# A change to a kernel

A Trainium2 kernel in raw Bass. Each change is traced through the code before it is run; then its result is given, and at the end why.

## The inputs

From the reference program:

~~~python
D_MODEL = 2048
BATCH = 1
SEQ = 256
DEPTH = 1
CHUNK = 64
N_META = 16
Q_BLOCK = 128
N_BRANCH = 2
BRANCH_WIDTH = D_MODEL // 2
HD_A = 128
H_A = BRANCH_WIDTH // HD_A
KV_A = H_A // 2
ROT_A = HD_A // 4
H_IDX = D_MODEL // 128
D_IDX = 64
ROT_IDX = D_IDX // 4
TOPK_MAX = 256
DK_B = 128
H_B = BRANCH_WIDTH // DK_B
DV_B = BRANCH_WIDTH // H_B
ROPE_THETA = 500000.0
EPS = 1e-6
SPLIT_SIZES = (H_A * HD_A, KV_A * HD_A, KV_A * HD_A, BRANCH_WIDTH,
               H_IDX * D_IDX, D_IDX, H_IDX,
               H_B * DK_B, H_B * DK_B, H_B * DV_B, BRANCH_WIDTH,
               N_BRANCH * D_MODEL)
N_IN = sum(SPLIT_SIZES)
GRID_W = 64
CTX_LEN = 256
D_MIX = D_MODEL
HEAD_DIM = 128
NA_WIDTH = D_MIX // 2
NA_HEADS = NA_WIDTH // HEAD_DIM
NA_KH = 8
NA_KW = 16
FN_WIDTH = D_MIX // 4
FN_GROUPS = 4
FN_GROUP_DIM = FN_WIDTH // FN_GROUPS
HY_WIDTH = D_MIX - NA_WIDTH - FN_WIDTH
HY_ORDER = 2
HY_BANDS = 16
HY_EMB = 1 + 2 * HY_BANDS
HY_FILTER_HIDDEN = 64
HY_FAST_DECAY = 0.3
def setup_inputs(seed=0):
    out = dict(first_inputs(seed))
    for name, value in second_inputs(seed + 1).items():
        if name != "x":
            out[name + "_2"] = value
    return out
def setup_inputs(seed=0):
    import zlib
    import numpy as np
    out = dict(_drawn_inputs(seed))
    spreads = {}
    factors = {'hgrn_lb_logits': 8.0,
     'norm_g': 4.465,
     'q_norm_g': 8.0,
     'k_norm_g': 8.0,
     'idx_k_norm_g': 8.0,
     'hgrn_out_norm_g': 21.387,
     'norm1_g_2': 39.354,
     'norm2_g_2': 38.294,
     'na_rpb_2': 200.0,
     'hy_conv_b_2': 200.0,
     'hy_b1_2': 8.0,
     'hy_b2_2': 8.0,
     'hy_freq_2': 8.0,
     'hy_bias_2': 37.088,
     'mix_norm_g_2': 200.0,
     'ffn_conv_b_2': 54.655,
     'final_norm_g_2': 20.584}
    for name, (base, spread) in spreads.items():
        noise = np.random.default_rng([zlib.crc32(name.encode()), seed]).standard_normal(out[name].shape)
        drawn = base * np.exp(spread * noise) if base else spread * noise
        out[name] = jnp.asarray(drawn.astype(out[name].dtype))
    for name, factor in factors.items():
        out[name] = (out[name] * factor).astype(out[name].dtype)
    return out
~~~

## The kernel

This version passes the check below. Parts that the changes do not touch are left out, as marked.

~~~python
import concourse.bass as bass
from concourse import mybir
from contextlib import ExitStack
import numpy as np
D = 2048
KT = D // 128
SEQ = 256
META = 16
T = META + SEQ
TOPK = 64
EPS = 1e-6
NEG = -1e30
GONE = -3e38
UC = 256
UW = KT * UC
HW = UW // 2
C_QA, C_KA, C_VA, C_ZA, C_QI, C_KI = 0, 1024, 1536, 2048, 3072, 4096
C_WI, C_QB, C_FB, C_IB, C_ZB, C_G = 4160, 4176, 5200, 6224, 7248, 8272
V_ADAB, V_NG, V_N1 = 0, 96, 112
V_N2, V_C, V_CC, V_HCW, V_HCB, V_MIX = 128, 144, 160, 176, 212, 224
# ... lines 21 to 28 left out
U0, KIND, NUNITS = {}, {}, 0
UKIND = []
for _n, _k, _c in PHASES:
    U0[_n] = NUNITS
    KIND[_n] = _k
    NUNITS += _c
# ... lines 35 to 41 stand in the diff
def evacuated(u, p):
    return (u - p) // 2 + 1 if u >= p else 0
def program(nc, A, out):
# ... lines 45 to 49 left out
    with ctx:
# ... lines 51 to 53 left out
        def S(name):
            if name not in sems:
                sems[name] = ctx.enter_context(nc.semaphore(name))
            return sems[name]
        raw = [sb(f"raw{i}", [128, UW]) for i in range(2)]
# ... lines 59 to 62 left out
        ada = sb("ada", [128, 8192])
        arena = sb("arena", [128, 21300])
        ident = sb("ident", [128, 128])
        mean1 = sb("mean1", [128, 128])
        cols = sb("cols", [128, V_END])
# ... lines 68 to 70 left out
        small = sb("small", [128, 128])
        modL = sb("modL", [128, 96])
        modC = sb("modC", [128, 32])
        gains = sb("gains", [128, 48])
        silc = sb("silc", [128, 32])
        ps = [ctx.enter_context(nc.psum_tensor(f"ps{i}", [128, 512], F32)) for i in range(8)]
# ... lines 77 to 80 left out
        def RA(a, *shape):
            n = int(np.prod(shape))
            v = ada[:, a:a + n]
            return v.rearrange("p (a b) -> p a b", a=shape[0]) if len(shape) == 2 else v
# ... lines 85 to 90 left out
        projC = R(9408, 3, 1536)
        oT = R(14016, 16 * 256)
# ... lines 93 to 95 left out
        perm = R(18960, 2, 128)
# ... lines 97 to 105 stand in the diff
        vc = R(14336, 2, 1024)
        xs1 = R(4096, 2, D)
        fhT = R(4096, 16 * 256)
        qkT = R(4096, 16 * 256)
        v2 = R(8192, 2, 1024)
# ... lines 111 to 113 left out
        y2a = R(16384, 2, 1024)
# ... lines 115 to 134 left out
        L2, P2, PT2 = RA(3072, 2, 512), RA(4096, 2, 512), RA(5120, 2, 512)
# ... lines 136 to 142 left out
        w_in = A["w_in"].rearrange("l (kt p) n -> p (l kt) n", p=128)
        w_br = A["w_branch"].rearrange("l b (kt p) n -> p (l b kt) n", p=128)
        w_o = A["w_out"].rearrange("l (kt p) n -> p (l kt) n", p=128)
# ... lines 146 to 152 left out
        w_ada = A["ada_w_2"].rearrange("l (kt p) n -> p (l kt) n", p=128)
        w_in2 = A["w_in_2"].rearrange("l (kt p) n -> p (l kt) n", p=128)
# ... lines 155 to 165 left out
        def units(eng, n, body):
            if n >= 4:
                with eng.Fori(0, n // 2) as j:
                    for i in range(2):
                        body(j * 2, i)
                if n % 2:
                    body(n - 1, 0)
            else:
                for i in range(n):
                    body(0, i)
        def stream(eng, split, name, evac, last=False):
            u0, n = U0[name], NU[name]
            def step(base, i):
                split(u0, base, i + 1, KIND[name])
                evac(base, i)
            m = n - 1
            if m >= 4:
                with eng.Fori(0, m // 2) as j:
                    for i in range(2):
                        step(j * 2, i)
                if m % 2:
                    step(m - 1, 0)
            else:
                for k in range(m):
                    step(0, k)
            if not last:
                split(u0 + n, 0, 0, UKIND[u0 + n])
            evac(n - 1 - (n - 1) % 2, (n - 1) % 2)
# ... lines 194 to 213 left out
        def _(sp):
# ... lines 215 to 232 left out
            def load(src, kind, u0, base, i, c):
                p = (u0 + i) % 2
                if u0 + i >= 2:
                    sp.wait_ge(S("split_lo"), base * 2 + 2 * (u0 + i) - 2)
                dst = raw[p][:, :].rearrange("p (kt n) -> p kt n", n=UC)
                sp.dma_start(dst, src[:, :, bass.ds(c, UC)]).then_inc(S(f"loaded{p}"), 16)
# ... lines 239 to 247 left out
            sp.wait_ge(S("split_lo"), 2 * u - 2)
            kv = raw[u % 2][:, :].rearrange("p (kt n) -> p kt n", n=UC)
            for d, c, n in ((0, C_KI, 64), (64, C_KI, 64), (128, C_WI, 16)):
                sp.dma_start(kv[:, :, d:d + n], w_in[:, :, c:c + n]).then_inc(S(f"loaded{u % 2}"), 16)
            for u, n, c0 in ((U0["B"], 2, C_KA), (U0["B"] + 2, 4, C_FB), (U0["C"], 2, C_VA), (U0["C"] + 2, 4, C_IB)):
                units(sp, n, lambda b, i: load(w_in, "Tx", u, b, i, b * UC + (c0 + UC * i)))
# ... lines 254 to 294 stand in the diff
            for dst, src in ((kF, A["k_F"]), (kG, A["k_G"]), (w3[0:64, :], A["hy_w3_2"].rearrange("a k n -> (a k) n")),
# ... lines 296 to 301 left out
                sp.dma_start(dst, src).then_inc(S("fh_in"), 16)
# ... lines 303 to 309 left out
            for rq in range(2):
                for h in range(8):
                    src = bass.AP(rpb.tensor, h * 465 + (5 - rq) * 31 + 15 - 63, [[1, 64], [31, 6], [1, 64]])
# ... lines 313 to 324 left out
            def down(name, c):
                def one(b, i):
                    p = (U0[name] + i) % 2
                    sp.wait_ge(S("split_lo"), b * 2 + 2 * (U0[name] + i) - 2)
                    sp.dma_start(rx(raw[p][:, :], 4), w_dn[:, bass.ds(b * 4 + 4 * i, 4), 1024 * c:1024 * c + 1024])\
                        .then_inc(S(f"loaded{p}"), 16)
# ... lines 331 to 336 left out
            sp.wait_ge(S("out"), 32)
# ... lines 338 to 350 stand in the diff
            def own(name):
                own_n[name] = own_n.get(name, 0) + 1
                act.wait_ge(S(name), own_n[name])
# ... lines 354 to 413 left out
                def f(base, i):
                    p = (U0[name] + i) % 2
                    for h in range(2):
                        act.wait_ge(S("mm_half"), base * 2 + (2 * (U0[name] + i) + h + 1))
                        c = nc.scalar.activation(dst[:, bass.ds(base * (2 * n) + (dst0 + (2 * i + h) * n), n)],
                                                 ps[2 * p + h][:, 0:n], ACT.Copy)
                    c.then_inc(S(f"gemm_free{p}"), 1)
# ... lines 421 to 469 left out
            P = RA(3072 + 544, 2, T)
            L = RA(3072, 2, T)
            PT = RA(4224, 2, 384)
            for a in range(16):
                act.wait_ge(S("at_max"), a + 1)
                if a >= 2:
                    act.wait_ge(S("at_tp"), a - 1)
                nc.scalar.activation(P[:, a % 2, :], L[:, a % 2, :], ACT.Exp, bias=small[:, 8 + a % 2:9 + a % 2],
                                     accum_out=small[:, 10 + a % 2:11 + a % 2]).then_inc(S("at_exp"), 1)
                own("at_exp")
                for b in ([a - 1] if a >= 1 else []) + ([a] if a == 15 else []):
# ... lines 481 to 488 stand in the diff
            own("hg_q")
# ... lines 490 to 493 left out
            nc.scalar.activation(small[:, 16:32], small[:, 16:32], ACT.Exp).then_inc(S("lb_exp"), 1)
# ... lines 495 to 498 left out
            E = R(0, 2048)
# ... lines 500 to 536 left out
            copy_planes(1, R(4096, 4096), lambda q: (wait_evacs(act, U0["E"] + 7), act.wait_ge(S("mm_half"), 2 * U0["F"])))
            nothing = lambda base, i: None
            stream(act, hi, "F", nothing)
            def ev_N(dst, name, dst0=0):
                def f(base, i):
                    p = (U0[name] + i) % 2
                    act.wait_ge(S("mm_half"), base * 2 + (2 * (U0[name] + i) + 2))
                    for t in range(2):
                        c = nc.scalar.activation(dst[:, t, bass.ds(base * UC + (dst0 + UC * i), UC)], ps[2 * p + t][:, 0:UC], ACT.Copy)
                    c.then_inc(S(f"gemm_free{p}"), 1)
                return f
# ... lines 548 to 554 stand in the diff
            wait_evacs(act, U0["F"] + 7)
            for t in range(2):
                rms(5 + t, x1[:, t, :], 128, D, scr2)
            planes(2, lambda kt: gains[:, kt:kt + 1], lambda kt: modL[:, kt:kt + 1], 256)
            stream(act, hi, "I1", ev_T(fhT, "I1", 256))
            wait_evacs(act, U0["I1"] + 7)
# ... lines 561 to 586 left out
            stream(act, hi, "I2", ev_T(qkT, "I2", 256))
            stream(act, hi, "J", ev_N(v2, "J"))
            def pt2(b):
# ... lines 590 to 596 stand in the diff
                if a >= 2:
                    act.wait_ge(S("na_tp"), a - 1)
                    act.wait_ge(S("na_inv"), a - 1)
                nc.scalar.activation(P2[:, a % 2, :], L2[:, a % 2, :], ACT.Exp, bias=small[:, 8 + a % 2:9 + a % 2],
                                     accum_out=small[:, 10 + a % 2:11 + a % 2]).then_inc(S("na_exp"), 1)
# ... lines 602 to 605 left out
            act.wait_ge(S("na_out"), 16)
# ... lines 607 to 641 left out
        def _(dve):
            own_n = {}
            def own(name):
                own_n[name] = own_n.get(name, 0) + 1
                dve.wait_ge(S(name), own_n[name])
            n_chain = [0]
            def chain(ins):
                n_chain[0] += 1
# ... lines 650 to 656 stand in the diff
                p = (u0 + i) % 2
                if kind == "DN":
                    dve.wait_ge(S("dn_hi"), base + (u0 + i - U0["M0"] + 1))
                    v.tensor_tensor(plo[:, 4 * p:4 * p + 4, 0:256], rx(actT[:, bass.ds(base * 1024 + 1024 * i, 1024)], 4),
                                    phi[:, 4 * p:4 * p + 4, 0:256].bitcast(F32), ALU.subtract).then_inc(S("dn_lo"), 1)
                for h in range(2):
                    dve.wait_ge(S("split_hi"), base * 2 + (2 * (u0 + i) + h + 1))
                    v.tensor_tensor(sview(kind, wlo[h], h), wview(kind, raw[p], h),
                                    sview(kind, whi[h], h).bitcast(F32), ALU.subtract).then_inc(S("split_lo"), 1)
# ... lines 666 to 676 left out
            def copy_planes(s, src):
                for q in range(4):
                    dve.wait_ge(S("cp_hi"), 4 * s + q + 1)
                    v.tensor_tensor(plo[:, 4 * q:4 * q + 4, 0:256], rx(src[:, 1024 * q:1024 * q + 1024], 4),
                                    phi[:, 4 * q:4 * q + 4, 0:256].bitcast(F32), ALU.subtract).then_inc(S("cp_lo"), 1)
# ... lines 682 to 686 left out
            none = lambda base, i: None
# ... lines 688 to 693 stand in the diff
            rt = RA(2048, 2, 512)
# ... lines 695 to 720 left out
            for qt in range(2):
                for h in range(16):
# ... lines 723 to 726 left out
                    v.scalar_tensor_tensor(sc, rl[:, s % 2, :], wi[:, qt, h:h + 1], adm[:, qt, :] if h == 0 else sc,
                                           ALU.mult, ALU.add).then_inc(S("ix_acc"), 1)
                    own("ix_acc")
                dve.wait_ge(S("ix_acc"), 16 * qt + 16)
                for _r in range(TOPK // 8):
                    chain(v.max(m8, sc))
# ... lines 733 to 738 stand in the diff
            dve.wait_ge(S("sel"), 2)
# ... lines 740 to 746 stand in the diff
                if a >= 2:
                    dve.wait_ge(S("at_exp"), a - 1)
                chain(v.scalar_tensor_tensor(L[:, a % 2, :], ps[4 + a % 2][:, 0:T], scale, selb[:, a // 8, :], ALU.mult, ALU.add))
                v.reduce_max(small[:, 8 + a % 2:9 + a % 2], L[:, a % 2, :], AX, negate=True).then_inc(S("at_max"), 1)
                own("at_max")
            def norm_p(a):
                dve.wait_ge(S("at_exp"), a + 1)
                chain(v.reciprocal(small[:, 12:13], small[:, 10 + a % 2:11 + a % 2]))
                v.tensor_scalar(P[:, a % 2, :], P[:, a % 2, :], small[:, 12:13], None, ALU.mult).then_inc(S("at_norm"), 1)
                own("at_norm")
            for a in range(16):
# ... lines 758 to 768 stand in the diff
            v.tensor_tensor(small[:, 24:32], l1, small[:, 40:48], ALU.subtract).then_inc(S("lb_diff"), 1)
# ... lines 770 to 782 left out
            G = R(0, 8, T)
            rst = R(3200, T)
            bx = RA(6144, 2048)
# ... lines 786 to 795 left out
            Qt, Kt, attn = RA(0, 2048), RA(2048, 2048), RA(4096, 2048)
            E = R(0, 2048)
            lvl = R(2176, 8, 128).bitcast(I32)
            chain(v.memset(attn, 0.0))
# ... lines 800 to 832 stand in the diff
            v.tensor_tensor(KD[:, :, 0:META], bm3, bm3[:, :, META - 1:META].to_broadcast([128, 8, META]), ALU.subtract)
            v.tensor_tensor(KD[:, :, META:144], bx3[:, :, 0:128], bx3[:, :, 127:128].to_broadcast([128, 8, 128]), ALU.subtract)\
# ... lines 835 to 840 left out
            v.tensor_tensor(Qt, q, E, ALU.mult).then_inc(S("q_in"), 1)
# ... lines 842 to 845 left out
            for h in range(8):
                dve.wait_ge(S("kd_mm"), h + 1)
                chain(v.tensor_copy(S1[:, h, :], ps[6 + h % 2][:, 0:128]))
                v.scalar_tensor_tensor(S2[:, h, :], S1[:, h, :], rx(E, 8)[:, h, 127:128], ps[6 + h % 2][:, 128:256],
                                       ALU.mult, ALU.add).then_inc(S("state"), 1)
                own("state")
            for g in range(4):
                dve.wait_ge(S("hg_root"), g + 1)
                w = slice(2048 + 512 * g, 2560 + 512 * g)
                chain(v.reciprocal(RA(4096 + 512 * g, 512), RA(2048 + 512 * g, 512)))
# ... lines 856 to 902 stand in the diff
                w = slice(1024 * c, 1024 * c + 1024)
                v.tensor_tensor(oT[:, w], oT[:, w], gz[:, w], ALU.mult).then_inc(S("y_done"), 1)
# ... lines 905 to 907 left out
            def merge(base, i):
                p = (U0["E"] + i) % 2
                for h in range(2):
                    dve.wait_ge(S("mm_half"), base * 2 + (2 * (U0["E"] + i) + h + 1))
                    ga = gz[:, bass.ds(base * 512 + (4096 + 256 * (2 * i + h)), 256)]
                    gb = gz[:, bass.ds(base * 512 + (8192 + 256 * (2 * i + h)), 256)]
                    v.tensor_tensor(ga, ga, ps[2 * p + h][:, 0:256], ALU.mult)
                    v.tensor_tensor(gb, gb, ps[2 * p + h][:, 256:512], ALU.mult).then_inc(S("gated"), 1)
# ... lines 916 to 924 stand in the diff
            def resid(base, i):
                p = (U0["F"] + i) % 2
                dve.wait_ge(S("mm_half"), base * 2 + (2 * (U0["F"] + i) + 2))
                for t in range(2):
# ... lines 929 to 945 stand in the diff
            stream(dve, lo, "I1", none)
# ... lines 947 to 1032 left out
            def na_logits(a):
                qt, h = a // 8, a % 8
# ... lines 1035 to 1038 left out
                chain(v.scalar_tensor_tensor(rx(L2[:, a % 2, 0:256], 4), rx(ps[4 + a % 2][:, 0:256], 4), scale, U[:, e0:e0 + 4, :], ALU.mult, ALU.add))
                chain(v.tensor_scalar(L2[:, a % 2, 256:512], ps[4 + a % 2][:, 256:512], scale, None, ALU.mult))
                v.reduce_max(small[:, 8 + a % 2:9 + a % 2], L2[:, a % 2, :], AX, negate=True).then_inc(S("na_max"), 1)
# ... lines 1042 to 1064 stand in the diff
                    if n >= 2:
                        dve.wait_ge(S("sp_mm"), n - 1)
# ... lines 1067 to 1130 left out
        def _(pe):
# ... lines 1132 to 1192 left out
            def phase(name, c0):
                units(pe, NU[name], lambda b, i: unit(KIND[name], c0, U0[name], b, i))
            def down(name, c):
                def one(b, i, first=False, final=False):
                    unit("DN", c, U0[name], b, i, first, final)
                one(0, 0, first=True)
                with pe.Fori(0, 4) as j:
                    for i in range(2):
# ... lines 1201 to 1214 stand in the diff
                        pe.wait_ge(S("pl_tmp"), 16 * s + kt - 3)
# ... lines 1216 to 1222 left out
            for t, (c0, n) in enumerate(VEC_TILES):
                nc.tensor.transpose(ps[4 + t][:, 0:n], vecs[0:n, t, :], ident[0:n, 0:n]).then_inc(S("vec_tp"), 1)
# ... lines 1225 to 1228 left out
            phase("A", META)
            phase("K", META)
# ... lines 1231 to 1236 stand in the diff
            def turn(c):
# ... lines 1238 to 1243 left out
            for c in range(13):
                if c < NNORM:
# ... lines 1246 to 1248 left out
                        pe.wait_ge(S("nk_root"), c - 1)
# ... lines 1250 to 1255 stand in the diff
                qt, h = s // 16, s % 16
                r = slice(64 * (h % 2), 64 * (h % 2) + 64)
                if s >= 4:
# ... lines 1259 to 1264 stand in the diff
            PT = RA(4224, 2, 384)
            def qk(a):
                qt, h = a // 8, a % 8
                if a >= 2:
# ... lines 1269 to 1296 stand in the diff
                    pe.wait_ge(S("lv_qk"), l + 1)
                for g in range(4):
                    if l >= 1:
                        pe.wait_ge(S("lv_sel"), 4 * (l - 1) + g + 1)
                    c, h0 = g % 2, 4 * (g // 2)
                    for h in range(h0, h0 + 4):
                        w = slice(256 * h + 128 * c, 256 * h + 128 * c + 128)
                        kk = Kt[:, w] if l < 7 else f[:, T * h + META + 128 * c:T * h + META + 128 * c + 128]
# ... lines 1305 to 1312 stand in the diff
                if h >= 2:
                    pe.wait_ge(S("kd_t"), h - 1)
                nc.tensor.transpose(ps[4 + h % 2][0:META, 0:128], KD[:, h, 0:META], ident[:, :])
                nc.tensor.transpose(ps[4 + h % 2][:, 128:256], KD[:, h, META:144], ident[:, :]).then_inc(S("kd_tp"), 1)
# ... lines 1317 to 1329 left out
            for g in range(4):
                for h in (2 * g, 2 * g + 1):
                    for c in range(2):
# ... lines 1333 to 1336 left out
                        mm(o, (S2 if c else S1)[:, h, :], Qt[:, 256 * h + 128 * c:256 * h + 128 * c + 128], start=False, stop=True)\
                            .then_inc(S("hg_mm"), 1)
# ... lines 1339 to 1353 stand in the diff
            pe.wait_ge(S("mod_set"), 5)
            planes(1, rows(ctxr))
# ... lines 1356 to 1362 stand in the diff
            pe.wait_ge(S("pl_lo"), 48)
            phase("I1", 0)
            for j in range(12):
# ... lines 1366 to 1369 left out
                nc.tensor.transpose(ps[4 + j % 4][:, 128:256], cv[:, j % 2, 128:256], ident[:, :]).then_inc(S("hy_tp"), 1)
# ... lines 1371 to 1421 left out
            def qk2(a):
                qt, h = a // 8, a % 8
# ... lines 1424 to 1429 left out
            for c in range(6):
                if c >= 4:
# ... lines 1432 to 1456 stand in the diff
                    mm(ps[4 + j // 4][:, 128 * (j % 4):128 * (j % 4) + 128], mean1[:, :], diag[:, j % 2, :], start=True, stop=True)\
                        .then_inc(S("sp_mm"), 1)
            pe.wait_ge(S("na_out"), 16)
# ... lines 1460 to 1474 left out
def constants():
# ... lines 1476 to 1515 left out
    F = np.concatenate([c, s], 1)
    K["k_F"] = np.ascontiguousarray(F.reshape(2, 128, 512).transpose(1, 0, 2)).astype(f)
    G = 2 * F.T / 512
# ... lines 1519 to 1569 left out
~~~

## The check

Each version is built for the chip and then run in the instruction-level simulator with its race detector on. The run must end, and the outputs must be finite and agree with the reference within bounds. A version can fail by a data race, a semaphore race, a deadlock, NaN or inf, wrong values, a read of memory that it has not written, or a refusal by the build. The simulator fills memory that was never written with NaN and refuses most reads of bytes that still belong to an earlier tile.

## Change 1, to the kernel above

~~~diff
--- before.py
+++ after.py
@@ -35,7 +35,8 @@
     UKIND += [_k] * _c
 NU = {n: c for n, _, c in PHASES}
 DMAS = [3 if k == "K" else 1 for k in UKIND]
-LOADS = [sum(DMAS[v] for v in range(u % 2, u + 1, 2)) for u in range(NUNITS)]
+ADA_UNITS = 48
+LOADS = [sum(DMAS[v] for v in range(u % 2, u + 1, 2)) + (ADA_UNITS // 2 if u > U0["D0"] else 0) for u in range(NUNITS)]
 FF = 5632
 SECTIONS = 6
 SH1, SC1, G1, SH2, SC2, G2 = range(SECTIONS)
@@ -97,9 +98,6 @@
         rope = R(19216, 4, T)
         gz = R(0, 48 * 256)
         x1 = R(0, 2, D)
-        ada_slot = [RA(0, D), RA(D, D)]
-        acc = [RA(2 * D, D), RA(3 * D, D)]
-        ACC = [0, 0, 0, 1, 0, 1]
         ctxr = R(8192, 2, D)
         scr2 = R(16384, D)
         kcT = R(12288, 8 * 256)
@@ -254,41 +252,41 @@
                 if u == U0["C"]:
                     adm = RA(0, 2, T)
                     sp.dma_start(adm, A["k_adm"]).then_inc(S("adm_in"), 16)
-            def load_ada(sec, kt0, base, i):
-                for a in range(2):
-                    n0 = 16 * sec + kt0 + 2 * i + a
-                    if n0 >= 2:
-                        sp.wait_ge(S("ada_acc"), base * 2 + n0)
-                    sp.dma_start(ada_slot[a].unsqueeze(1), w_ada[:, bass.ds(base * 2 + (kt0 + 2 * i + a), 1), D * sec:D * sec + D])\
-                        .then_inc(S(f"ada_in{a}"), 16)
-            for i in range(2):
-                load(w_in, "Tx", U0["D0"], 0, i, C_ZA + UC * i)
+            def load_ada(base, i):
+                if isinstance(base, int) and base == 0:
+                    sp.wait_ge(S("split_lo"), 2 * U0["D0"] + 2 * i)
+                else:
+                    sp.wait_ge(S("ada_mm"), base * 2 + (2 * i - 2))
+                sec, kp = (base + i) // 8, (base + i) % 8
+                sp.dma_start(raw[i][:, :].rearrange("p (kt n) -> p kt n", n=D), w_ada[:, 2 * kp:2 * kp + 2, D * sec:D * sec + D])\
+                    .then_inc(S(f"loaded{i}"), 16)
+            load(w_in, "Tx", U0["D0"], 0, 0, C_ZA)
+            for k in range(0, 22, 2):
+                for i in range(2):
+                    load_ada(k, i)
             sp.wait_ge(S("att_out"), 16)
             sp.dma_start(R(2176, 8 * 128).bitcast(I32), A["k_lvl"]).then_inc(S("hg_in"), 16)
             sp.dma_start(R(3200, T), A["k_rst"]).then_inc(S("hg_in"), 16)
-            sp.wait_ge(S("hg_done"), 4)
-            for i in range(2):
-                load_ada(0, 0, 0, i)
-            for i in range(2, 8):
+            for k in range(22, ADA_UNITS, 2):
+                for i in range(2):
+                    load_ada(k, i)
+            sp.wait_ge(S("ada_mm"), 2 * ADA_UNITS)
+            for i in range(1, 8):
                 load(w_in, "Tx", U0["D0"], 0, i, (C_ZA if i < 4 else C_ZB - 4 * UC) + UC * i)
-                load_ada(0, 0, 0, i)
-            def phase(src, name, c0, sec=None, kt0=0):
-                def one(b, i):
-                    load(src, "", U0[name], b, i, b * UC + (c0 + UC * i))
-                    if sec is not None:
-                        load_ada(sec, kt0, b, i)
-                units(sp, NU[name], one)
-            phase(w_in, "D1", C_G, 1)
-            phase(w_in, "D2", C_G + 2048, 2)
-            phase(w_br, "E", 0, 3)
+            def phase(src, name, c0):
+                units(sp, NU[name], lambda b, i: load(src, "", U0[name], b, i, b * UC + (c0 + UC * i)))
+            phase(w_in, "D1", C_G)
+            phase(w_in, "D2", C_G + 2048)
+            phase(w_br, "E", 0)
             sp.wait_ge(S("y_done"), 4)
             sp.dma_start(x1, A["x"].rearrange("b (t p) n -> p (b t) n", p=128)).then_inc(S("x_again"), 16)
-            phase(w_o, "F", 0, 4)
+            phase(w_o, "F", 0)
             wait_evacs(sp, U0["E"] + 7)
             sp.dma_start(ctxr, A["ctx_2"].rearrange("b (t p) n -> p (b t) n", p=128)).then_inc(S("ctx_in"), 16)
-            phase(w_in2, "G", 1024, 5)
-            phase(w_in2, "H", 2048, 5, 8)
-            units(sp, 2, lambda b, i: load(w_in2, "", U0["I1"], b, i, b * UC + (3072 + UC * i)))
+            phase(w_in2, "G", 1024)
+            phase(w_in2, "H", 2048)
+            for i in range(2):
+                load(w_in2, "", U0["I1"], 0, i, 3072 + UC * i)
             sp.wait_ge(S("pl_tp"), 16 * 3)
             def row(v):
                 return v.rearrange("a (b n) -> (a b) n", b=1)
@@ -338,13 +336,6 @@
         @block.gpsimd
         def _(pool):
             nc.gpsimd.memset(mean1[:, :], 1.0 / 128).then_inc(S("mean1_set"), 1)
-            pool.wait_ge(S("hg_done"), 4)
-            for a in range(2):
-                nc.gpsimd.memset(acc[a], 0.0).then_inc(S("acc_zero"), 1)
-            for sec in range(4):
-                pool.wait_ge(S("ada_red"), sec + 1)
-                for a in ((0, 1) if sec < 2 else (ACC[sec],)):
-                    nc.gpsimd.memset(acc[a], 0.0).then_inc(S("acc_zero"), 1)
         @block.scalar
         def _(act):
             own_n = {}
@@ -481,8 +472,8 @@
                     act.wait_ge(S("at_tp"), b + 1)
                     if b >= 2:
                         act.wait_ge(S("at_pv"), b - 1)
-                    nc.scalar.activation(PT[0:META, b % 2, 0:128], ps[6][0:META, 0:128], ACT.Copy)
-                    nc.scalar.activation(PT[:, b % 2, 128:384], ps[6][:, 128:384], ACT.Copy).then_inc(S("at_pt"), 1)
+                    nc.scalar.activation(PT[0:META, b % 2, 0:128], ps[6 + b % 2][0:META, 0:128], ACT.Copy)
+                    nc.scalar.activation(PT[:, b % 2, 128:384], ps[6 + b % 2][:, 128:384], ACT.Copy).then_inc(S("at_pt"), 1)
                     own("at_pt")
             act.wait_ge(S("att_out"), 16)
             nc.scalar.activation(projA[:, 4096:6144], projA[:, 4096:6144], ACT.Silu).then_inc(S("hg_q"), 1)
@@ -548,7 +539,7 @@
             act.wait_ge(S("ctx_in"), 16)
             for t in range(2):
                 rms(3 + t, ctxr[:, t, :], 128, D, scr2)
-            act.wait_ge(S("gains_set"), 2)
+            act.wait_ge(S("gains_set"), 3)
             planes(1, lambda kt: gains[:, 16 + kt:17 + kt], lambda kt: modC[:, kt:kt + 1], 256)
             stream(act, hi, "G", ev_T(kcT, "G", 256))
             stream(act, hi, "H", ev_N(vc, "H"))
@@ -590,7 +581,7 @@
                 act.wait_ge(S("na_tp"), b + 1)
                 if b >= 2:
                     act.wait_ge(S("na_pv"), b - 1)
-                nc.scalar.activation(PT2[:, b % 2, :], ps[6][:, :], ACT.Copy).then_inc(S("na_pt"), 1)
+                nc.scalar.activation(PT2[:, b % 2, :], ps[6 + b % 2][:, :], ACT.Copy).then_inc(S("na_pt"), 1)
                 own("na_pt")
             for a in range(16):
                 act.wait_ge(S("na_max"), a + 1)
@@ -650,7 +641,6 @@
                 ins.then_inc(S("dve_chain"), 1)
                 dve.wait_ge(S("dve_chain"), n_chain[0])
             v = nc.vector
-            v.memset(small[:, 1:2], 1.0).then_inc(S("ada_acc"), 1)
             v.memset(small[:, 0:1], EPS).then_inc(S("eps_set"), 1)
             own("eps_set")
             def lo(u0, base, i, kind):
@@ -688,6 +678,16 @@
             lo(0, 0, 0, "Tx")
             for ph in ("A", "K", "B", "C"):
                 stream(dve, lo, ph, none)
+            def modulation(sec):
+                dve.wait_ge(S("ada_mm"), 16 * (sec + 1))
+                w = slice(16 * sec, 16 * sec + 16)
+                o = ps[2 + sec % 2][:, 0:32].rearrange("p (j two) -> p j two", two=2)
+                b = cols[:, V_ADAB + 16 * sec:V_ADAB + 16 * sec + 16]
+                if sec < 2:
+                    v.tensor_tensor(modC[:, w], o[:, :, 1], b, ALU.add).then_inc(S("modc_set"), 1)
+                    own("modc_set")
+                v.tensor_tensor(modL[:, w], o[:, :, 0], b, ALU.add).then_inc(S("mod_set"), 1)
+                own("mod_set")
             wait_evacs(dve, U0["D0"] - 1)
             dve.wait_ge(S("rope_in"), 32)
             dve.wait_ge(S("idxk_in"), 32)
@@ -733,6 +733,7 @@
                     chain(v.match_replace(sc, m8, sc, GONE))
                 v.tensor_scalar(selb[:, qt, :], sc, GONE / 1.5, NEG, ALU.is_gt, ALU.mult).then_inc(S("sel"), 1)
                 own("sel")
+            modulation(0)
             L = RA(3072, 2, T)
             P = RA(3072 + 544, 2, T)
             scale = 128 ** -0.5
@@ -740,7 +741,7 @@
             def att_out(a):
                 qt, h = a // 8, a % 8
                 dve.wait_ge(S("at_pv"), a + 1)
-                v.tensor_copy(oT[:, 256 * h + 128 * qt:256 * h + 128 * qt + 128], ps[7][:, 0:128]).then_inc(S("att_out"), 1)
+                v.tensor_copy(oT[:, 256 * h + 128 * qt:256 * h + 128 * qt + 128], ps[a % 2][:, 0:128]).then_inc(S("att_out"), 1)
                 own("att_out")
             def logits(a):
                 dve.wait_ge(S("at_qk"), a + 1)
@@ -758,11 +759,14 @@
                 logits(a)
                 if a >= 1:
                     norm_p(a - 1)
-                if a >= 2:
-                    att_out(a - 2)
+                if a >= 3:
+                    att_out(a - 3)
+                if a == 8:
+                    modulation(1)
             norm_p(15)
-            att_out(14)
-            att_out(15)
+            for a in (13, 14, 15):
+                att_out(a)
+            modulation(2)
             l0, l1 = cols[:, V_LB:V_LB + 8], cols[:, V_LB + 8:V_LB + 16]
             chain(v.tensor_tensor(small[:, 40:48], l0, l1, ALU.max))
             chain(v.tensor_tensor(small[:, 16:24], l0, small[:, 40:48], ALU.subtract))
@@ -800,33 +804,38 @@
             chain(v.memset(Qt, 0.0))
             chain(v.memset(Kt, 0.0))
             dve.wait_ge(S("hg_q"), 1)
+            def halves(t, m):
+                return t.rearrange("p (n two m) -> p n two m", two=2, m=m)
+            def distances(l):
+                m = 64 >> l
+                bv, ev = halves(bx, m), halves(E, m)
+                anc = bv[:, :, 0, m - 1:m].to_broadcast([128, 2048 // (2 * m), m])
+                v.tensor_tensor(ev[:, :, 1, :], bv[:, :, 1, :], anc, ALU.subtract)
+                v.tensor_tensor(ev[:, :, 0, :], anc, bv[:, :, 0, :], ALU.subtract).then_inc(S("lv_diff"), 1)
+            distances(0)
             for l in range(8):
-                m = 64 >> l
                 if l < 7:
-                    nb = 256 // (2 * m)
-                    bv = bx.rearrange("p (n two m) -> p n two m", two=2, m=m)
-                    ev = E.rearrange("p (n two m) -> p n two m", two=2, m=m)
-                    anc = bv[:, :, 0, m - 1:m].to_broadcast([128, 8 * nb, m])
-                    v.tensor_tensor(ev[:, :, 1, :], bv[:, :, 1, :], anc, ALU.subtract)
-                    v.tensor_tensor(ev[:, :, 0, :], anc, bv[:, :, 0, :], ALU.subtract).then_inc(S("lv_diff"), 1)
-                    own("lv_diff")
+                    m = 64 >> l
                     dve.wait_ge(S("lv_exp"), l + 1)
                     if l >= 1:
                         dve.wait_ge(S("lv_mm"), 4 * l)
-                    qv = q.rearrange("p (n two m) -> p n two m", two=2, m=m)
-                    Qv = Qt.rearrange("p (n two m) -> p n two m", two=2, m=m)
                     Kv = Kt.rearrange("p (h n two m) -> p h n two m", h=8, two=2, m=m)
                     kv = kx.rearrange("p h (n two m) -> p h n two m", two=2, m=m)
                     e4 = E.rearrange("p (h n two m) -> p h n two m", h=8, two=2, m=m)
-                    v.tensor_tensor(Qv[:, :, 1, :], qv[:, :, 1, :], ev[:, :, 1, :], ALU.mult)
+                    v.tensor_tensor(halves(Qt, m)[:, :, 1, :], halves(q, m)[:, :, 1, :], halves(E, m)[:, :, 1, :], ALU.mult)
                     v.tensor_tensor(Kv[:, :, :, 0, :], kv[:, :, :, 0, :], e4[:, :, :, 0, :], ALU.mult).then_inc(S("lv_qk"), 1)
                     own("lv_qk")
+                    if l < 6:
+                        distances(l + 1)
                 for g in range(4):
                     dve.wait_ge(S("lv_mm"), 4 * l + g + 1)
                     at = rx(attn[:, 512 * g:512 * g + 512], 4)
                     v.copy_predicated(at, lvl[:, l, :].unsqueeze(1).to_broadcast([128, 4, 128]), rx(ps[4 + g][:, :], 4))\
                         .then_inc(S("lv_sel"), 1)
-                    own("lv_sel")
+                    if g == 3:
+                        dve.wait_ge(S("lv_sel"), 4 * l + 4)
+                if l == 4:
+                    modulation(3)
             KD = RA(2048, 8, 144)
             bm3, bx3 = rx(bm, 8), rx(bx, 8)
             dve.wait_ge(S("lv_mm"), 32)
@@ -856,47 +865,14 @@
                 v.scalar_tensor_tensor(oT[:, w], oT[:, w], cols[:, V_ON:V_ON + 1], RA(4096 + 512 * g, 512),
                                        ALU.mult, ALU.mult).then_inc(S("hg_done"), 1)
                 own("hg_done")
-            def ada_step(sec, kt0=0):
-                def f(base, i):
-                    for a in range(2):
-                        n0 = 16 * sec + kt0 + 2 * i + a
-                        k = base * 2 + (kt0 + 2 * i + a)
-                        dve.wait_ge(S(f"ada_in{a}"), base * 16 + 16 * ((n0 - a) // 2 + 1))
-                        dve.wait_ge(S("ada_acc"), base * 2 + (n0 + 1))
-                        if sec < 2:
-                            v.scalar_tensor_tensor(acc[1], ada_slot[a], silc[:, bass.ds(k + 16, 1)], acc[1], ALU.mult, ALU.add)
-                        v.scalar_tensor_tensor(acc[ACC[sec]], ada_slot[a], silc[:, bass.ds(k, 1)], acc[ACC[sec]], ALU.mult, ALU.add)\
-                            .then_inc(S("ada_acc"), 1)
-                return f
-            def both(f, g):
-                def r(base, i):
-                    f(base, i)
-                    g(base, i)
-                return r
-            ZEROED = [2, 4, 6, 6, 7, 8]
-            def modulation(sec):
-                dve.wait_ge(S("ada_red"), sec + 1)
-                w = slice(16 * sec, 16 * sec + 16)
-                if sec < 2:
-                    v.tensor_tensor(modC[:, w], ps[5][:, 0:16], cols[:, V_ADAB + 16 * sec:V_ADAB + 16 * sec + 16], ALU.add)
-                v.tensor_tensor(modL[:, w], ps[4][:, 0:16], cols[:, V_ADAB + 16 * sec:V_ADAB + 16 * sec + 16], ALU.add)\
-                    .then_inc(S("mod_set"), 1)
-                own("mod_set")
-            dve.wait_ge(S("silc_set"), 1)
-            dve.wait_ge(S("acc_zero"), ZEROED[0])
-            stream(dve, lo, "D0", ada_step(0))
-            modulation(0)
-            dve.wait_ge(S("acc_zero"), ZEROED[1])
-            stream(dve, lo, "D1", ada_step(1))
-            modulation(1)
-            v.scalar_tensor_tensor(gains[:, 0:16], modL[:, 16:32], 1.0, cols[:, V_N1:V_N1 + 16], ALU.add, ALU.mult).then_inc(S("gains_set"), 1)
-            own("gains_set")
-            v.scalar_tensor_tensor(gains[:, 16:32], modC[:, 16:32], 1.0, cols[:, V_N1:V_N1 + 16], ALU.add, ALU.mult).then_inc(S("gains_set"), 1)
-            own("gains_set")
-            dve.wait_ge(S("acc_zero"), ZEROED[2])
-            stream(dve, lo, "D2", ada_step(2))
-            modulation(2)
-            dve.wait_ge(S("acc_zero"), ZEROED[3])
+            for sec in (4, 5):
+                modulation(sec)
+            for o, m, w in ((0, modL[:, 16:32], V_N1), (16, modC[:, 16:32], V_N1), (32, modL[:, 64:80], V_N2)):
+                v.scalar_tensor_tensor(gains[:, o:o + 16], m, 1.0, cols[:, w:w + 16], ALU.add, ALU.mult).then_inc(S("gains_set"), 1)
+                own("gains_set")
+            stream(dve, lo, "D0", none)
+            stream(dve, lo, "D1", none)
+            stream(dve, lo, "D2", none)
             dve.wait_ge(S("gz_act"), 1)
             dve.wait_ge(S("hg_done"), 4)
             for c in range(4):
@@ -916,9 +892,7 @@
                     dve.wait_ge(S("gated"), base * 2 + (2 * i + h + 1))
                     m = v.tensor_tensor(ga, ga, gb, ALU.add)
                 m.then_inc(S(f"gemm_free{p}"), 1)
-            stream(dve, lo, "E", both(merge, ada_step(3)))
-            modulation(3)
-            dve.wait_ge(S("acc_zero"), ZEROED[4])
+            stream(dve, lo, "E", merge)
             wait_evacs(dve, U0["E"] + 7)
             copy_planes(1, R(4096, 4096))
             dve.wait_ge(S("x_again"), 16)
@@ -929,17 +903,12 @@
                     c = x1[:, t, bass.ds(base * UC + UC * i, UC)]
                     m = v.tensor_tensor(c, c, ps[2 * p + t][:, 0:UC], ALU.add)
                 m.then_inc(S(f"gemm_free{p}"), 1)
-            stream(dve, lo, "F", both(resid, ada_step(4)))
-            modulation(4)
-            v.scalar_tensor_tensor(gains[:, 32:48], modL[:, 64:80], 1.0, cols[:, V_N2:V_N2 + 16], ALU.add, ALU.mult).then_inc(S("gains_set"), 1)
-            own("gains_set")
-            dve.wait_ge(S("acc_zero"), ZEROED[5])
+            stream(dve, lo, "F", resid)
             for t in range(2):
                 normed(3 + t, ctxr[:, t, :], ctxr[:, t, :], 128)
             planes(1, 256)
-            stream(dve, lo, "G", ada_step(5))
-            stream(dve, lo, "H", ada_step(5, 8))
-            modulation(5)
+            stream(dve, lo, "G", none)
+            stream(dve, lo, "H", none)
             for t in range(2):
                 normed(5 + t, xs1[:, t, :], x1[:, t, :], 128)
             planes(2, 256)
@@ -1042,23 +1011,23 @@
                 own("na_max")
             def na_inv(a):
                 dve.wait_ge(S("na_exp"), a + 1)
-                v.reciprocal(small[:, 12 + a % 2:13 + a % 2], small[:, 10 + a % 2:11 + a % 2]).then_inc(S("na_inv"), 1)
+                v.reciprocal(small[:, 96 + a % 4:97 + a % 4], small[:, 10 + a % 2:11 + a % 2]).then_inc(S("na_inv"), 1)
                 own("na_inv")
             def na_out(a):
                 qt, h = a // 8, a % 8
                 dve.wait_ge(S("na_pv"), a + 1)
-                v.tensor_scalar(y2a[:, qt, 128 * h:128 * h + 128], ps[7][:, 0:128], small[:, 12 + a % 2:13 + a % 2], None, ALU.mult)\
+                v.tensor_scalar(y2a[:, qt, 128 * h:128 * h + 128], ps[a % 2][:, 0:128], small[:, 96 + a % 4:97 + a % 4], None, ALU.mult)\
                     .then_inc(S("na_out"), 1)
                 own("na_out")
             for a in range(16):
                 na_logits(a)
-                if a >= 2:
-                    na_out(a - 2)
                 if a >= 1:
                     na_inv(a - 1)
-            na_out(14)
+                if a >= 3:
+                    na_out(a - 3)
             na_inv(15)
-            na_out(15)
+            for a in (13, 14, 15):
+                na_out(a)
             def spread(k, sec):
                 for j in range(16):
                     n = 16 * k + j
@@ -1201,14 +1170,22 @@
                         one(j * 2, i + 1)
                 one(0, 9)
                 one(0, 10, final=True)
-            def reduce(sec):
-                pe.wait_ge(S("ada_acc"), 16 * sec + 17)
-                if sec:
-                    pe.wait_ge(S("mod_set"), sec)
-                for a, b in (((1, 5), (0, 4)) if sec < 2 else ((ACC[sec], 4),)):
+            n_ada = [0]
+            def ada(n=1):
+                for _n in range(n):
+                    k, a = n_ada[0] // 2, n_ada[0] % 2
+                    if k >= ADA_UNITS:
+                        return
+                    n_ada[0] += 1
+                    sec, kt = k // 8, 2 * (k % 8) + a
+                    if a == 0:
+                        pe.wait_ge(S(f"loaded{k % 2}"), 16 * (LOADS[U0["D0"] - 1 + k % 2] + k // 2 + 1))
+                    if kt == 0 and sec >= 2:
+                        pe.wait_ge(S("mod_set"), sec - 1)
                     for j in range(16):
-                        l = mm(ps[b][:, j:j + 1], acc[a][:, 128 * j:128 * j + 128], small[:, 1:2], start=True, stop=True)
-                l.then_inc(S("ada_red"), 1)
+                        l = mm(ps[2 + sec % 2][:, 2 * j:2 * j + 2], raw[k % 2][:, D * a + 128 * j:D * a + 128 * j + 128],
+                               silc[:, kt:kt + 17:16], start=kt == 0 and j == 0, stop=kt == KT - 1 and j == 15, skip_group_check=True)
+                    l.then_inc(S("ada_mm"), 1)
             def planes(s, srcs):
                 for kt in range(KT):
                     if kt >= 4:
@@ -1231,6 +1208,7 @@
             phase("B", META)
             phase("C", META)
             wait_evacs(pe, U0["D0"] - 1)
+            pe.wait_ge(S("silc_set"), 1)
             pe.wait_ge(S("rope_in"), 32)
             pe.wait_ge(S("mean1_set"), 1)
             sq = RA(1024, 2, 512)
@@ -1250,6 +1228,7 @@
                     mm(ps[4 + c % 2][:, 0:w], mean1[:, :], sq[:, c % 2, 0:w], start=True, stop=True).then_inc(S("nk_mean"), 1)
                 if c >= 1:
                     turn(c - 1)
+                ada()
             turn(12)
             pe.wait_ge(S("nk_turned"), 13)
             for s in range(32):
@@ -1259,6 +1238,8 @@
                     pe.wait_ge(S("ix_relu"), s - 3)
                 qi = projA[r, 256 * (h // 2) + 128 * qt:256 * (h // 2) + 128 * qt + 128]
                 mm(ps[4 + s % 4][:, 0:T], qi, kiT[r, :], start=True, stop=True).then_inc(S("ix_mm"), 1)
+                if s % 3 == 2:
+                    ada()
             pe.wait_ge(S("ix_relu"), 32)
             L = RA(3072, 2, T)
             P = RA(3072 + 544, 2, T)
@@ -1269,28 +1250,37 @@
                     pe.wait_ge(S("at_max"), a - 1)
                 qa = projA[:, 2048 + 256 * h + 128 * qt:2048 + 256 * h + 128 * qt + 128]
                 mm(ps[4 + a % 2][:, 0:T], qa, projB[:, T * (h // 2):T * (h // 2) + T], start=True, stop=True).then_inc(S("at_qk"), 1)
+            def pv(a):
+                h = a % 8
+                pe.wait_ge(S("at_pt"), a + 1)
+                if a >= 2:
+                    pe.wait_ge(S("att_out"), a - 1)
+                g = slice(128 * (h // 2), 128 * (h // 2) + 128)
+                o = ps[a % 2][:, 0:128]
+                mm(o, projC[0:META, 0, g], PT[0:META, a % 2, 0:128], start=True, stop=False)
+                mm(o, projC[:, 1, g], PT[:, a % 2, 128:256], start=False, stop=False)
+                mm(o, projC[:, 2, g], PT[:, a % 2, 256:384], start=False, stop=True).then_inc(S("at_pv"), 1)
+            ada(2)
             qk(0)
             for a in range(16):
-                qt, h = a // 8, a % 8
                 if a + 1 < 16:
                     qk(a + 1)
+                ada()
                 pe.wait_ge(S("at_norm"), a + 1)
+                if a >= 2:
+                    pe.wait_ge(S("at_pt"), a - 1)
+                b = 6 + a % 2
+                nc.tensor.transpose(ps[b][0:META, 0:128], P[:, a % 2, 0:META], ident[:, :])
+                nc.tensor.transpose(ps[b][:, 128:256], P[:, a % 2, META:144], ident[:, :])
+                nc.tensor.transpose(ps[b][:, 256:384], P[:, a % 2, 144:T], ident[:, :]).then_inc(S("at_tp"), 1)
                 if a >= 1:
-                    pe.wait_ge(S("at_pt"), a)
-                nc.tensor.transpose(ps[6][0:META, 0:128], P[:, a % 2, 0:META], ident[:, :])
-                nc.tensor.transpose(ps[6][:, 128:256], P[:, a % 2, META:144], ident[:, :])
-                nc.tensor.transpose(ps[6][:, 256:384], P[:, a % 2, 144:T], ident[:, :]).then_inc(S("at_tp"), 1)
-                pe.wait_ge(S("at_pt"), a + 1)
-                if a >= 1:
-                    pe.wait_ge(S("att_out"), a)
-                g = slice(128 * (h // 2), 128 * (h // 2) + 128)
-                mm(ps[7][:, 0:128], projC[0:META, 0, g], PT[0:META, a % 2, 0:128], start=True, stop=False)
-                mm(ps[7][:, 0:128], projC[:, 1, g], PT[:, a % 2, 128:256], start=False, stop=False)
-                mm(ps[7][:, 0:128], projC[:, 2, g], PT[:, a % 2, 256:384], start=False, stop=True).then_inc(S("at_pv"), 1)
+                    pv(a - 1)
+            pv(15)
             pe.wait_ge(S("att_out"), 16)
             Qt, Kt, attn = RA(0, 2048), RA(2048, 2048), RA(4096, 2048)
             q = projA[:, 4096:6144]
             f = projB[:, 4 * T:12 * T]
+            ada(12)
             pe.wait_ge(S("hg_q"), 1)
             for l in range(8):
                 if l < 7:
@@ -1305,8 +1295,10 @@
                         qq = Qt[:, w] if l < 7 else q[:, w]
                         x = mm(ps[4 + g][:, 128 * (h - h0):128 * (h - h0) + 128], kk, qq, start=True, stop=True)
                     x.then_inc(S("lv_mm"), 1)
+                ada(3)
             KD = RA(2048, 8, 144)
             KDT = R(2176, 2, 256)
+            ada(6)
             pe.wait_ge(S("kd"), 1)
             pe.wait_ge(S("lv_sel"), 32)
             def kdt(h):
@@ -1339,15 +1331,14 @@
             for g in range(4):
                 pe.wait_ge(S("hg_sq"), g + 1)
                 mm(ps[4 + g][:, :], mean1[:, :], RA(512 * g, 512), start=True, stop=True).then_inc(S("hg_mean"), 1)
-            for sec, ph in enumerate(("D0", "D1", "D2")):
+            ada(2 * ADA_UNITS)
+            pe.wait_ge(S("mod_set"), SECTIONS)
+            for ph in ("D0", "D1", "D2"):
                 phase(ph, META)
-                reduce(sec)
             pe.wait_ge(S("cp_lo"), 4)
             phase("E", 0)
-            reduce(3)
             pe.wait_ge(S("cp_lo"), 8)
             phase("F", 0)
-            reduce(4)
             def rows(src):
                 return lambda kt: [(src[:, t, 128 * kt:128 * kt + 128], 128) for t in range(2)]
             pe.wait_ge(S("rows_normed"), 5)
@@ -1356,7 +1347,6 @@
             pe.wait_ge(S("pl_lo"), 32)
             phase("G", 0)
             phase("H", 0)
-            reduce(5)
             pe.wait_ge(S("rows_normed"), 7)
             pe.wait_ge(S("mod_set"), 6)
             planes(2, rows(xs1))
@@ -1432,25 +1422,29 @@
                     pe.wait_ge(S("bias_set"), c - 3)
                 mm(ps[4 + c % 4][:, :], flip, Uraw[:, 8 * c:8 * c + 8, :], start=True, stop=True).then_inc(S("flipped"), 1)
             pe.wait_ge(S("bias_set"), 6)
+            def pv2(a):
+                h = a % 8
+                pe.wait_ge(S("na_pt"), a + 1)
+                if a >= 2:
+                    pe.wait_ge(S("na_out"), a - 1)
+                g = slice(128 * h, 128 * h + 128)
+                for kt in range(4):
+                    l = mm(ps[a % 2][:, 0:128], PT2[:, a % 2, 128 * kt:128 * kt + 128], (v2 if kt < 2 else vc)[:, kt % 2, g],
+                           start=kt == 0, stop=kt == 3)
+                l.then_inc(S("na_pv"), 1)
             qk2(0)
             for a in range(16):
-                qt, h = a // 8, a % 8
                 if a + 1 < 16:
                     qk2(a + 1)
                 pe.wait_ge(S("na_exp"), a + 1)
+                if a >= 2:
+                    pe.wait_ge(S("na_pt"), a - 1)
+                for kt in range(4):
+                    l = nc.tensor.transpose(ps[6 + a % 2][:, 128 * kt:128 * kt + 128], P2[:, a % 2, 128 * kt:128 * kt + 128], ident[:, :])
+                l.then_inc(S("na_tp"), 1)
                 if a >= 1:
-                    pe.wait_ge(S("na_pt"), a)
-                for kt in range(4):
-                    l = nc.tensor.transpose(ps[6][:, 128 * kt:128 * kt + 128], P2[:, a % 2, 128 * kt:128 * kt + 128], ident[:, :])
-                l.then_inc(S("na_tp"), 1)
-                pe.wait_ge(S("na_pt"), a + 1)
-                if a >= 1:
-                    pe.wait_ge(S("na_out"), a)
-                g = slice(128 * h, 128 * h + 128)
-                for kt in range(4):
-                    l = mm(ps[7][:, 0:128], PT2[:, a % 2, 128 * kt:128 * kt + 128], (v2 if kt < 2 else vc)[:, kt % 2, g],
-                           start=kt == 0, stop=kt == 3)
-                l.then_inc(S("na_pv"), 1)
+                    pv2(a - 1)
+            pv2(15)
             def spread(k):
                 for j in range(16):
                     pe.wait_ge(S("diag"), 16 * k + j + 1)
~~~

### Trace

1. The diff in order.
 - `LOADS` gains 24 for units after `U0["D0"]`, D0's first unit. `ada_slot`, `acc` and `ACC` go.
 - SP: `load_ada` now fills `raw[i]` with two kt rows and increments `loaded{i}`. Only D0 unit 0 is loaded early.
 - Pool: the `acc` memsets go.
 - ACT: `PT` and `PT2` copies read `ps[6 + b % 2]`; one wait becomes `gains_set` 3.
 - DVE: the `small[:, 1:2]` memset goes; `modulation` reads `ps[2 + sec % 2]`. Attention outputs use `ps[a % 2]`, one step later. `distances` runs a level ahead, and `lv_sel` is waited once per level. The `ada_step` work goes, and the three gains are computed together.
 - DVE second attention: inverses in `small[:, 96 + a % 4]`.
 - PE: `ada()` replaces `reduce`; both attentions delay pv by one step.

2. Does `raw[i]` match the streamed units' parity? Twelve query units (A), one K, six B and six C put D0 at 25. The A count is inferred from the 6144-column `projA`, because the `PHASES` line is left out. Unit 24 uses `raw[0]` and unit 25 `raw[1]`. `load_ada(0, 0)` waits `split_lo` 50, so unit 24 is split. `load_ada(0, 1)` waits 52, so unit 25 is split; the end of `stream("C")` splits it. The slots are free.

3. Semaphore totals. PE waits `16 * (LOADS[U0["D0"] - 1 + k % 2] + k // 2 + 1)`. For k=0 that is LOADS[24]+1; for k=1 LOADS[25]+1, which counts D0 unit 0 and carries no 24. k=46 and 47 add 24. Unit 26 then has LOADS[24]+24+1, exactly what the constant gives.

4. Reuse of raw. Unit k waits `ada_mm` 2k-2: k=2 waits 2, k=21 waits 40, k=47 waits 92. Unit k-2 ends at increment 2(k-2)+2 = 2k-2. Streamed loads resume after `ada_mm` 96. No DMA overwrites a weight being read.

5. Operands. `raw` holds 4096 columns, two rows of 2048. `D * a + 128 * j` ends at 4096. `silc[:, kt:kt+17:16]` takes kt and kt+16, at the last kt 15 and 31. The even output column gives the old `acc[ACC[sec]]` sum for `modL`, the odd one, in sections 0 and 1, that of `acc[1]` for `modC`. `raw` is subtracted from an F32 view in `lo`, and the matmul is SBUF to PSUM. The `mm` definition is left out, so its handling of `skip_group_check` cannot be read.

6. Can sixteen column pairs share one bank? Only kt=0, j=0 has `start`. The Trainium skill's PSUM page says that a first matmul clears the bits of the bank in the quadrants written, and later ones without it overwrite where clear and add where set. Pair j=1 overwrites at kt=0 and adds from kt=1. No second start comes before sec+2.

7. Bank reuse. Section 2 writes `ps[2]` after `mod_set` 1, section 3 `ps[3]` after 2, section 4 after 3, section 5 after 4. DVE waits `ada_mm` 16(sec+1) before reading, when PE is on the other bank. `modC` is written before the `mod_set` increment. C's evacuations are waited before `ada` starts, and D0's matmuls wait `mod_set` 6.

8. Do `ada` calls deadlock? Counts: 13 in the norm loop, 10 in the index loop (s=2..29), then 2: total 25. Attention makes 41. Index 32 falls at a=7 and needs `mod_set` 1, set by `modulation(0)` before DVE's attention. `modulation(1)` at DVE a=8 needs 32 increments, reached at PE a=6. SP loads k up to 21 before waiting `att_out` 16; unit 21 needs 40, available by 41. The attention needs k=20 at most.

9. After attention `ada(12)` reaches 53, enough for `modulation(2)` at 48. Levels add 3 each: index 64 falls at l=3 and needs `mod_set` 3. `modulation(3)` after DVE level 4 needs 64, available after l=3 (65). After l=7 there are 77; `ada(6)` crosses index 80 and needs `mod_set` 4, set at level 4. The final call reaches 96. The cycle closes nowhere.

10. `silc_set` is now waited on PE before attention. The ACT line that raises it is left out, as are the `hg_mm` output bank lines; neither can be judged. The printed non-GEMM work there uses banks 4 to 7.

11. First attention. Transposes(a) write `ps[6 + a % 2]` after `at_pt` a-1, so copy a-2 is finished. `pv(a)` waits `at_pt` a+1 and `att_out` a-1, so output a-2 has left `ps[a % 2]`. DVE trip 3 does `att_out(0)`, needing `pv(0)`, issued in PE trip 1 after `at_norm` 2 from DVE trip 2. For a=15 the tail `pv(15)` needs `att_out` 14, from the tail `att_out(13)`. ACT's PT slot b waits `at_pv` b-1. It drains.

12. Second attention. At trip a, inverse a-1 is written while a-3 is read: with a=4, slots 3 and 1. Inverse 4 in slot 0 comes at trip 5, after `na_out(0)` at trip 3. ACT's sum slot waits `na_inv` a-1. `pv2` follows ACT's copy, which follows ACT's J evacuation on its FIFO queue. PE waits `na_out` 16 afterwards. Columns 96 to 99 of `small` exist (width 128); no printed line uses them otherwise.

13. `distances`. Level l+1 overwrites E after `own("lv_qk")` has finished both readers; ACT's exponential of level l is already waited. ACT's next one waits on `lv_diff`. Removing the own wait leaves `lv_exp` l+1 as the transitive one. Level 6 is the last issued, at l=5. The four `copy_predicated` per level touch disjoint attn columns, and `lv_sel` 4l+4 precedes the next level.

14. Gains. Three increments exist, and ACT waits 3 before using them. Inputs are own-waited. Bias columns in `cols` come through the PE wait on `silc_set`, then `ada_mm`. The D, G and H phases keep their loads without ada. No printed reader of `ada_red`, `acc_zero` or `ada_acc` remains.

15. Forecast: a pass. The riskiest new access is PE reading `raw[k % 2]` while SP refills it, closed by `sp.wait_ge(S("ada_mm"), base * 2 + (2 * i - 2))`. What remains is the omitted place of `silc_set` and of the `hg_mm` banks.

Verdict before the run: it passes the check (chance of passing: 80 in 100).

### Result

The version passed the check.

## Why change 1 passed

A near version deadlocked:

~~~text
DeadlockException: Deadlock detected!
simulate(): machine quiescent with 5 timeline(s) still parked — deadlock:
  Core 0: DVE waits for PE, PE waits for SP, SP waits for DVE.
  The program has branches, so an instruction said to be still to come may never run.
  Core 0: DVE is stuck at I-3920 (EventSemaphore, just before kernel.py:750): at_qk (Sem202) is 9 and must be >= 10. PE I-7740 (Matmult, kernel.py:1252) would add 1, but comes 25 instructions after I-7712, where PE is stuck; 6 more instructions would add to it.
[cut]
~~~

From that version to this one:

~~~diff
--- before.py
+++ after.py
@@ -262,5 +262,5 @@
                     .then_inc(S(f"loaded{i}"), 16)
             load(w_in, "Tx", U0["D0"], 0, 0, C_ZA)
-            for k in range(0, 16, 2):
+            for k in range(0, 22, 2):
                 for i in range(2):
                     load_ada(k, i)
@@ -268,5 +268,5 @@
             sp.dma_start(R(2176, 8 * 128).bitcast(I32), A["k_lvl"]).then_inc(S("hg_in"), 16)
             sp.dma_start(R(3200, T), A["k_rst"]).then_inc(S("hg_in"), 16)
-            for k in range(16, ADA_UNITS, 2):
+            for k in range(22, ADA_UNITS, 2):
                 for i in range(2):
                     load_ada(k, i)
~~~

The place most easily broken is SP's in-order list. After the early ada loads SP sits at `sp.wait_ge(S("att_out"), 16)`, and `att_out` 16 needs PE to finish attention, while PE calls `ada()` in every attention trip.

PE has made 13 + 10 + 2 = 25 calls before the loop, so trip a uses index 25 + a. The last is index 40, unit k = 20. `for k in range(0, 22, 2)` loads units 0 to 21 ahead of that wait. Unit 21 itself needs `ada_mm` 40, reached at a = 14, so SP does not block the attention.

The near version stopped at `range(0, 16, 2)`, units 0 to 15. Index 32 is the first needing unit 16 and falls at a = 7. `qk(8)` has been issued by then and `qk(9)` has not, which gives the message's `at_qk` 9 with DVE needing 10. PE likely waits on `loaded0` for unit 16, SP likely on `att_out` 16; for these two the message as printed names no semaphore. DVE cannot give the missing outputs.

The deciding rule comes from the code and the message: loads that PE consumes before `att_out` 16 must precede SP's wait for it. `modulation(1)` needs 32 increments, done at a = 6, and is not the block.

On a chip. No chip run of this version is shown, and a pass in the simulator leaves that open.

The trace in hindsight. The forecast was right. Step 8 decided it: 25 calls before attention, 41 after, k = 20 at most, SP loading up to 21 before `att_out` 16. Those counts recompute, and so do the waits of step 4 and the 53, 65, 77 of step 9. One detail of step 5 is reversed: `lo` subtracts the F32 view of the high part from `raw`, not `raw` from that view; nothing in the forecast rests on it. Step 10's banks 4 to 7 leave out the first attention's outputs, which step 11 rightly puts in `ps[a % 2]`; `ada` writes banks 2 and 3, so they do not meet. Step 15 named the refill of `raw` as the riskiest access, whereas the near run shows that the early load range is a narrow margin too. Step 2 inferred the A count of 12 from left-out lines. The placing of `silc_set`, the `hg_mm` banks and the handling of `skip_group_check` in `mm` also lay in left-out lines; the pass settles these doubts for the simulator only.

To carry over. When weight loads are interleaved with another phase on an in-order queue, count the consumer's calls up to the event that the loader waits for, and check that the highest unit consumed is issued before that wait.
